# A change to a kernel

A Trainium2 kernel in raw Bass. Each change is traced through the code before it is run; then its result is given, and at the end why.

## The inputs

From the reference program:

~~~python
D_MODEL = 1024
BATCH = 1
SEQ = 512
DEPTH = 2
DEC_BATCH = 8
DEC_SEQ = 1
PAST_LEN = 2048
PAGE_SIZE = 128
N_A_LAYERS = DEPTH // 2
N_B_LAYERS = DEPTH - N_A_LAYERS
D_FF = 2816
HG_HEADS = 8
HG_DK = D_MODEL // HG_HEADS
HG_DV = D_MODEL // HG_HEADS
HG_CHUNK = 64
MLA_HEADS = 8
QK_NOPE = 128
QK_ROPE = 64
V_HEAD = 128
KV_RANK = 256
Q_RANK = 384
ROPE_THETA = 10000.0
Q_BLOCK = 128
EPS = 1e-6
SM_SCALE = (QK_NOPE + QK_ROPE) ** -0.5
kernel_name = 'hgrn2_mla_yoco_macaron_step'
_drawn_inputs = setup_inputs
def setup_inputs(seed: int = 0) -> dict:
    key = jax.random.key(seed)
    ks = iter(jax.random.split(key, 40))
    D = D_MODEL
    n_pages = PAST_LEN // PAGE_SIZE
    n_pool = (DEC_BATCH * n_pages * 5) // 4
    def nrm(shape, scale):
        return scale * jax.random.normal(next(ks), shape, jnp.float32)
    def gain(shape):
        return 1.0 + nrm(shape, 0.02)
    page_table = jax.random.permutation(next(ks), n_pool)[: DEC_BATCH * n_pages]
    page_table = page_table.reshape(DEC_BATCH, n_pages).astype(jnp.int32)
    return {
        'x_prompt': nrm((BATCH, SEQ, D), 1.0),
        'x_sample': nrm((DEC_BATCH, DEC_SEQ, D), 1.0),
        'c_prompt': nrm((BATCH, D), 1.0),
        'c_sample': nrm((DEC_BATCH, D), 1.0),
        'state_hgrn': nrm((N_A_LAYERS, DEC_BATCH, HG_HEADS, HG_DK, HG_DV), 0.5),
        'cache_ckv': nrm((n_pool, PAGE_SIZE, KV_RANK), 1.0),
        'cache_krope': nrm((n_pool, PAGE_SIZE, QK_ROPE), 1.0),
        'page_table': page_table,
        'w_ada': nrm((DEPTH, D, 9 * D), 0.5 * D ** -0.5),
        'b_ada': nrm((DEPTH, 9 * D), 0.02),
        'g_norm': gain((DEPTH, 3, D)),
        'w_ffn_gu': nrm((DEPTH, 2, D, 2 * D_FF), D ** -0.5),
        'w_ffn_down': nrm((DEPTH, 2, D_FF, D), D_FF ** -0.5),
        'hg_w_in': nrm((N_A_LAYERS, D, 4 * D), D ** -0.5),
        'hg_lb': nrm((N_A_LAYERS + 1, D), 0.5),
        'hg_g_out': gain((N_A_LAYERS, D)),
        'hg_w_out': nrm((N_A_LAYERS, D, D), D ** -0.5),
        'kv_w_ada': nrm((D, 2 * D), 0.5 * D ** -0.5),
        'kv_b_ada': nrm((2 * D,), 0.02),
        'kv_g_norm': gain((D,)),
        'kv_w_down': nrm((D, KV_RANK + QK_ROPE), D ** -0.5),
        'kv_g_latent': gain((KV_RANK,)),
        'kv_w_uk': nrm((KV_RANK, MLA_HEADS, QK_NOPE), KV_RANK ** -0.5),
        'kv_w_uv': nrm((KV_RANK, MLA_HEADS, V_HEAD), KV_RANK ** -0.5),
        'q_w_down': nrm((N_B_LAYERS, D, Q_RANK), D ** -0.5),
        'q_g_norm': gain((N_B_LAYERS, Q_RANK)),
        'q_w_up': nrm((N_B_LAYERS, Q_RANK, MLA_HEADS, QK_NOPE + QK_ROPE), Q_RANK ** -0.5),
        'attn_w_out': nrm((N_B_LAYERS, MLA_HEADS * V_HEAD, D), (MLA_HEADS * V_HEAD) ** -0.5),
        'g_final': gain((D,)),
    }
def setup_inputs(seed=0):
    import zlib
    import numpy as np
    out = dict(_drawn_inputs(seed))
    spreads = {}
    factors = {'cache_ckv': 5.157,
     'cache_krope': 8.0,
     'g_norm': 3.114,
     'hg_g_out': 8.0,
     'kv_g_norm': 8.438,
     'kv_g_latent': 8.012,
     'q_g_norm': 8.0,
     'g_final': 2.732,
     'kv_b_ada': 2.759}
    for name, (base, spread) in spreads.items():
        noise = np.random.default_rng([zlib.crc32(name.encode()), seed]).standard_normal(out[name].shape)
        drawn = base * np.exp(spread * noise) if base else spread * noise
        out[name] = __import__('jax').numpy.asarray(drawn.astype(out[name].dtype))
    for name, factor in factors.items():
        out[name] = (out[name] * factor).astype(out[name].dtype)
    return out
~~~

## The kernel

This version passes the check below. Parts that the changes do not touch are left out, as marked.

~~~python
from contextlib import ExitStack, contextmanager
import concourse.bass as bass
from concourse import mybir
F32 = mybir.dt.float32
F32R = mybir.dt.float32r
U32 = mybir.dt.uint32
I32 = mybir.dt.int32
ALU = mybir.AluOpType
ACT = mybir.ActivationFunctionType
AX_X = mybir.AxisListType.X
P = 128
D = 1024
KD = D // P
# ... lines 14 to 16 left out
HT = NT // 2
DFF = 2816
MF = DFF // P
MFA = 12
MFB = MF - MFA
H = 8
KV = 256
RK = KV // P
RQ = 384
QK = RQ // P
ROPE = 64
PAST = 2048
PAGE = 128
NPG = PAST // PAGE
SEQS = 1 + NS
# ... lines 32 to 37 stand in the diff
ADA_L = 9 * D // ADA_W
C_L0, C_KV, C_L1 = 0, 72, 88
# ... lines 40 to 42 left out
NEG = -3.0e38
K_ID, K_ROT, K_CAUS, K_COMB, K_NEW, K_END = 0, 128, 256, 384, 400, 464
# ... lines 45 to 51 stand in the diff
    def add(self, key, by=1):
        self.n[key] = self.n.get(key, 0) + by
    def at(self, key, extra=0, times=1):
        v = self.n.get(key, 0) * times + extra
# ... lines 56 to 66 stand in the diff
            step = self.n[k] - before.get(k, 0)
            assert step == per.get(k, 0), (k, step, per.get(k, 0))
            self.n[k] = before.get(k, 0) + count * step
        self.per = {}
def hgrn_events(project):
    t = (lambda a, n: [("tiles", a, n)]) if project else (lambda a, n: [])
    ada = (lambda j: [("ada", j, 0)]) if project else (lambda j: [])
    comb = (lambda j: [("comb", j, 0)]) if project else (lambda j: [])
# ... lines 75 to 83 left out
def build(nc, a, y_prompt, y_sample, st_prompt, st_sample, ckv_prompt, kr_prompt, ckv_sample, kr_sample):
    ctx = ExitStack()
    with ctx:
        at = [(nc.sbuf_base + 63) // 64 * 64]
        def place(name, shape, dt=F32, where=None):
            words = 1
            for s in shape[1:]:
                words *= s
            off = at[0] if where is None else where
            if where is None:
                at[0] += (4 * words + 63) // 64 * 64
            return nc.alloc_sbuf_tensor_at(name, list(shape), dt, offset=off)
        def group(first, *parts):
            out, off = [], first
            for name, shape, dt in parts:
                words = 1
# ... lines 100 to 104 left out
        def sem(name):
            return ctx.enter_context(nc.semaphore(name))
# ... lines 107 to 115 stand in the diff
        amod = place("amod", [P, KD, SEQS])
        gate = place("gate", [P, KD * SEQS])
        sc18 = place("sc18", [P, KD, 2 * SEQS], F32R)
# ... lines 119 to 122 left out
        comb = cst[0:2 * SEQS, K_COMB:K_COMB + SEQS]
# ... lines 124 to 165 left out
        (qz, qc_hi, qc_lo, qn, qrz, qr, kn, vh, ukt), e8 = group(
            ar, ("qz", [P, QK, NT], F32), ("qc_hi", [P, QK, NT], F32R), ("qc_lo", [P, QK, NT], F32R),
            ("qn", [P, 2, NT], F32), ("qrz", [P, NT], F32), ("qr", [P, 2, NT], F32), ("kn", [P, 2, NP], F32),
            ("vh", [P, 4, 2 * P], F32), ("ukt", [P, 2, RK, P], F32))
# ... lines 170 to 183 left out
        ps = ctx.enter_context(nc.psum_tensor("ps", [P, 8, 512], F32))
        pair = [ps[:, 2 * b:2 * b + 2, 0:HT] for b in range(3)]
# ... lines 186 to 191 left out
        landed = [sem(f"weights_landed{r}") for r in range(RAW)]
        hi_done = sem("hi_half_written")
        split_done = sem("lo_half_written")
        slot_used = sem("slot_multiplied")
# ... lines 196 to 205 left out
        chain = sem("vector_step")
# ... lines 207 to 212 left out
        gate_done = sem("gate_chunk_multiplied")
# ... lines 214 to 236 left out
        z_done = sem("latent_chunk_multiplied")
# ... lines 238 to 292 left out
        def _(sp):
            T = Tally()
            def slot(loads):
# ... lines 296 to 304 stand in the diff
                def loads(w):
                    d = w[:, 0:kn * width].rearrange("p (k n) -> p k n", k=kn)
                    return [(d[:, 0:h, :], view[:, k0:k0 + h, bass.ds(col, width)]),
                            (d[:, h:kn, :], view[:, k0 + h:k0 + kn, bass.ds(col, width)])]
                return slot(loads)
            def gate_up(view, m):
                def loads(w):
                    d = w.rearrange("p (k g n) -> p k g n", k=KD, g=2)
                    return [(d[:, :, g, :], view[:, :, g, bass.ds(m * P, P)]) for g in range(2)]
# ... lines 314 to 324 left out
            def ffn(l, j, ada=None):
                for m0, mn, kn in ((0, MFA, MFA // 2), (MFA, MFB, MFB // 2)):
                    if ada is not None:
                        view, first = ada
                        with T.loop(sp, mn // 2, {"slot": 4}) as i:
                            for q in range(2):
                                gate_up(gu_v[l, j], i * 2 + (m0 + q))
                                columns(view, i * (2 * ADA_W) + (first + m0 + q) * ADA_W, ADA_W)
                    else:
                        with T.loop(sp, mn // 4, {"slot": 4}) as i:
                            for q in range(4):
                                gate_up(gu_v[l, j], i * 4 + (m0 + q))
                        for q in range(mn // 4 * 4, mn):
                            gate_up(gu_v[l, j], m0 + q)
                    with T.loop(sp, 2, {"slot": 4}) as i:
                        for q in range(2):
                            for s in range(2):
                                columns(dn_v[l, j], i * 512 + q * 256, 256, m0 + s * kn, kn)
            def hgrn_project(h):
                def loads(w, g0=0):
                    d = w.rearrange("p (k g n) -> p k g n", k=KD, g=2)
                    return [(d[:, :, g, :], hg_v[:, :, g0 + g, bass.ds(h * P, P)]) for g in range(2)]
# ... lines 347 to 368 left out
            for hp in range(4):
                def loads(w, hp=hp):
                    d = w[:, 0:QK * 384].rearrange("p (k n) -> p k n", k=QK)
                    out = []
                    for s in range(2):
                        out.append((d[:, :, s * P:(s + 1) * P], qu_v[:, :, 2 * hp + s, 0:P]))
                        out.append((d[:, :, 256 + s * ROPE:256 + (s + 1) * ROPE], qu_v[:, :, 2 * hp + s, P:P + ROPE]))
                    return out
# ... lines 377 to 401 left out
        def _(pool):
# ... lines 403 to 468 left out
                pool.wait_ge(nat_out[j], 64)
                pool.wait_ge(y_out[j], 32)
# ... lines 471 to 482 stand in the diff
                    pe.matmul(out[:, t, :], wh, xh[:, c], start=start, stop=False)
# ... lines 484 to 495 stand in the diff
            def ada():
# ... lines 497 to 507 stand in the diff
            def ada_comb():
                pe.wait_ge(rows_copied, T.at("ada"))
                if T.n.get("comb", 0) or T.i is not None:
                    pe.wait_ge(mods_added, T.at("comb"))
# ... lines 512 to 529 left out
            def sum_squares(n, out=2):
# ... lines 531 to 535 left out
                    mm.then_inc(stats_done, 1)
                T.add("sq", n)
# ... lines 538 to 546 stand in the diff
                chunk(pair[1], hi, lo, P, hn_hi, hn_lo, KD).then_inc(slot_used, 1)
                if fresh:
                    T.add("hn", KD)
                T.add("up")
                T.add("slot")
            def down(kn):
                with T.loop(pe, 2, {"slot": 4, "res": 4}):
# ... lines 554 to 560 stand in the diff
                                for k in range(kn):
                                    c = slice(m * P, (m + 1) * P)
                                    mm = tile(pair[m], hi[:, k, c], lo[:, k, c], hid_hi[:, s * kn + k, :],
                                              hid_lo[:, s * kn + k, :], s == 0 and k == 0, s == 1 and k == kn - 1)
                                if s == 1 and m == 0:
                                    mm.then_inc(res_done, 1)
                            mm.then_inc(slot_used, 1)
                            T.add("slot")
                        T.add("res", 2)
            def ffn(with_ada):
                for half, mn in ((0, MFA), (1, MFB)):
                    pe.wait_ge(x_upd, T.at("res", 2))
                    by_hand = 2 if with_ada else mn % 4 or 4
                    for m in range(by_hand):
                        hidden(half == 0 and m == 0, with_ada and (half or m))
                        if with_ada:
                            ada()
                    if with_ada:
                        with T.loop(pe, (mn - 2) // 2, {"slot": 4, "up": 2, "ada": 2, "comb": 2}):
                            for q in range(2):
                                hidden(False, True)
                                ada()
                    else:
                        with T.loop(pe, (mn - by_hand) // 4, {"slot": 4, "up": 4}):
                            for q in range(4):
                                hidden()
                    T.add("hid", mn)
                    pe.wait_ge(hid_done, T.at("hid"))
                    down(mn // 2)
                if with_ada:
                    ada_comb()
# ... lines 592 to 601 stand in the diff
                    T.add("slot")
                    T.add("res", 2)
            def hgrn_step(events, q, first):
# ... lines 605 to 610 left out
                for kind, j, n in events:
                    if kind == "tiles":
                        for idx in range(j, j + n):
                            c, k = divmod(idx, KD)
# ... lines 615 to 633 stand in the diff
                            mm = tile(pair[c % 2], hi[:, k, col:col + P], lo[:, k, col:col + P], hn_hi[:, k, :],
                                      hn_lo[:, k, :], k == 0, k == 7)
                            if k == 7:
                                mm.then_inc(slot_used if c % 2 else proj_mid, 1)
# ... lines 638 to 740 left out
            per = {"slot": 8, "ada": 4, "comb": 4, "proj": 2, "att": 30, "att0": 15, "att1": 15, "level": 16, "head": 2}
# ... lines 742 to 747 left out
            out_projection(True)
            sum_squares(KD)
# ... lines 750 to 762 stand in the diff
            pe.wait_ge(z_read, 2)
            sum_squares(RK, 1)
# ... lines 765 to 767 left out
            mm.then_inc(z_done, 1)
# ... lines 769 to 778 left out
            sum_squares(KD)
            ffn(False)
# ... lines 781 to 791 stand in the diff
                T.add("slot")
            pe.wait_ge(z_read, 5)
            sum_squares(QK, 1)
# ... lines 795 to 801 stand in the diff
                if hp:
                    pe.wait_ge(o_read, 2 * hp)
                chunk(pair[1], hi, lo, P, qc_hi, qc_lo, QK).then_inc(q_done, 1)
                pe.wait_ge(q_copied, 6 * hp + 1)
                chunk(pair[0], hi, lo, 2 * P, qc_hi, qc_lo, QK).then_inc(slot_used, 1)
                T.add("slot")
                pe.wait_ge(q_copied, 6 * hp + 3)
                for t in range(2):
# ... lines 810 to 816 stand in the diff
                        pe.matmul(ps[:, s, :], wh, ck_hi[:, r, 0:NP], start=(r == 0), stop=False)
# ... lines 818 to 838 left out
                mm.then_inc(slot_used, 1)
                T.add("slot")
                pe.matmul(ps[0:ROPE, 4 + b, 4 * NS:5 * NS], ident[:, ROPE:P], qr[:, 1, NP:NT], start=True, stop=True
                          ).then_inc(att_done[b], 1)
# ... lines 843 to 849 stand in the diff
                        th, tl = ck_hi[:, r, c * P:(c + 1) * P], ck_lo[:, r, c * P:(c + 1) * P]
                        pe.matmul(o, th, hi[:, r, :], start=(r == 0), stop=False)
                        pe.matmul(o, tl, hi[:, r, :], start=False, stop=False)
                        mm = pe.matmul(o, th, lo[:, r, :], start=False, stop=(r == 1))
                mm.then_inc(slot_used, 1)
# ... lines 855 to 887 left out
            per = {"seq": 2, "seq0": 1, "seq1": 1, "ct": 8}
            with T.loop(pe, NS // 2, per):
                for q in range(2):
# ... lines 891 to 940 left out
                    for r in range(RK):
                        mm = pe.transpose(ps[:, 7, r * H:(r + 1) * H], ol[:, r * P:(r + 1) * P], ident[0:H, 0:H])
                    mm.then_inc(olt_done, 1)
# ... lines 944 to 950 stand in the diff
                for r in range(RK):
                    wh, wl = hi[:, r, h * P:(h + 1) * P], lo[:, r, h * P:(h + 1) * P]
# ... lines 953 to 955 left out
            mm.then_inc(slot_used, 1)
# ... lines 957 to 973 left out
        def _(act):
            T = Tally()
            def split_hi():
# ... lines 977 to 992 stand in the diff
                act.wait_ge(slot_used, T.at("slot", 1))
                if T.n.get("ada", 0):
                    act.wait_ge(comb_done, T.at("ada"))
                act.activation(rows[:], ps[0:2 * SEQS, 6, 0:ADA_W], ACT.Copy).then_inc(rows_copied, 1)
                T.add("slot")
                T.add("ada")
# ... lines 999 to 1008 left out
            def squares(n, source):
                for c in range(n):
                    src = source(c)
                    if T.n.get("sq", 0) + c >= 2:
                        act.wait_ge(stats_done, T.at("sq", c - 1))
                    act.activation(sq[:, c % 2, :], src, ACT.Square).then_inc(sq_done, 1)
# ... lines 1015 to 1019 left out
            def x_chunk(first):
                def source(c):
                    if first:
                        act.wait_ge(x_placed, KD + 1)
                    else:
                        act.wait_ge(x_upd, T.at("res", 3 + c - KD))
# ... lines 1026 to 1038 left out
            def hidden():
                split_hi()
                act.wait_ge(gate_done, T.at("up", 1))
                if T.n.get("up", 0) >= 2:
                    act.wait_ge(up_read, T.at("up"))
# ... lines 1044 to 1076 stand in the diff
                    split_hi()
                    T.add("slot")
                T.add("res", KD)
            def hgrn_step(events, q, h):
# ... lines 1081 to 1085 left out
                for kind, j, n in events:
                    if kind == "tiles":
                        if j % 16 == 0:
                            split_hi()
                        for c in range(4):
                            if not j < 8 * (c + 1) <= j + n:
                                continue
                            if c == 0:
                                act.wait_ge(proj_mid, T.at("proj", 1, 2))
                                act.activation(two(sgq[:]), pair[0], ACT.Sigmoid).then_inc(act_part, 1)
                            elif c == 1:
                                act.wait_ge(slot_used, T.at("slot", 1))
                                act.activation(two(s1[:]), pair[1], ACT.Sigmoid)
                                act.activation(two(s2[:]), pair[1], ACT.Sigmoid, scale=-1.0).then_inc(f_read, 1)
                                T.add("slot")
                            elif c == 2:
                                act.wait_ge(proj_mid, T.at("proj", 2, 2))
                                act.activation(two(vv[:, 1 - q, :]), pair[0], ACT.Copy).then_inc(i_read, 1)
# ... lines 1104 to 1110 left out
                    elif kind == "vt":
                        src, done, count, read = att()
                        act.wait_ge(done, count)
                        act.activation(vn[:].rearrange("p c k -> p (c k)"), src, ACT.Copy).then_inc(read, 1)
                    elif kind == "kt":
                        src, done, count, read = att()
                        act.wait_ge(done, count)
                        act.activation(kn_n[:].rearrange("p c k -> p (c k)"), src, ACT.Copy).then_inc(read, 1)
                    elif kind == "outer":
                        src, done, count, read = att()
# ... lines 1121 to 1126 left out
                    elif kind == "out":
                        src, done, count, read = att()
                        act.wait_ge(done, count)
                        act.activation(og[:, bass.ds(h, 1), 0:NP], src.unsqueeze(1), ACT.Copy).then_inc(read, 1)
                    elif kind == "outs":
                        src, done, count, read = att()
# ... lines 1133 to 1160 left out
                T.add("hnd", H)
            act.sem_inc(gate_read, 1)
# ... lines 1163 to 1169 stand in the diff
            act.activation(bias[:, 0:C_L1], ps[:, 5, 128:128 + C_L1], ACT.Copy).then_inc(start_c, 1)
            act.activation(bias[:, C_L1:NMOD], ps[:, 5, 256:256 + NMOD - C_L1], ACT.Copy).then_inc(start_c, 1)
# ... lines 1172 to 1180 left out
            per = {"slot": 8, "split": 8, "ada": 4, "proj": 2, "att": 30, "att0": 15, "att1": 15, "head": 2}
# ... lines 1182 to 1192 left out
            act.wait_ge(z_done, 1)
            act.activation(two(z[:, 0, :]), pair[0], ACT.Copy).then_inc(z_read, 1)
            act.wait_ge(slot_used, T.at("slot", 1))
            act.activation(two(z[:, 1, :]), pair[1], ACT.Copy).then_inc(z_read, 1)
# ... lines 1197 to 1204 left out
            for t in range(5):
# ... lines 1206 to 1209 left out
                dst = nat[:, t % 2, :] if t < 4 else ckn[:]
# ... lines 1211 to 1232 left out
            for hp in range(4):
# ... lines 1234 to 1248 left out
                src, done, count, read = att()
# ... lines 1250 to 1259 left out
                for u in range(9):
                    if u < 8:
                        w = 8 * hp + u
                        n = (u % 4 + 1) * P
                        src, done, count, read = att()
# ... lines 1265 to 1273 left out
            per = {"seq": 2, "ct": 8}
            with T.loop(act, NS // 2, per):
                for q in range(2):
                    def copy_pages(g):
                        b = 4 * (g % 2)
                        act.wait_ge(ct_t, T.at("ct", g + 1))
                        act.activation(cts[g % 2][:, 0:2, :], ps[:, b:b + 2, :], ACT.Copy).then_inc(ct_copied_a, 1)
# ... lines 1281 to 1297 left out
                    act.activation(pts[:, 0:NPG, :].rearrange("p a h -> p (a h)"), ps[:, 7, 0:NPG * H], ACT.Copy)
                    act.activation(pts[0:NS, NPG, :], ps[0:NS, 7, NPG * H:(NPG + 1) * H], ACT.Copy).then_inc(pts_copied, 1)
                    T.add("seq")
# ... lines 1301 to 1307 stand in the diff
                t, half = divmod(w, 2)
                act.wait_ge(y_t, w + 1)
                if t in (2, 3) and half == 0:
                    act.wait_ge(y_out[t % 2], 16)
                n = P if t < 4 else NS
                dst = ynat[:, t % 2, half * 512:(half + 1) * 512] if t < 4 else yns[:, half * 512:(half + 1) * 512]
                act.activation(dst, ps[0:n, 4 + w % 4, :], ACT.Copy).then_inc(y_copied, 1)
        @block.vector
        def _(dve):
            T = Tally()
            def link(ins):
                ins.then_inc(chain, 1)
                T.add("chain")
                dve.wait_ge(chain, T.at("chain"))
            def split_lo():
# ... lines 1323 to 1333 stand in the diff
                dve.tensor_tensor(mods[:, bass.ds(col, 2), :], ps[:, 7, 0:2 * SEQS].rearrange("p (c s) -> p c s", c=2),
                                  bias[:, bass.ds(col, 2)].unsqueeze(2).broadcast_to([P, 2, SEQS]), ALU.add
                                  ).then_inc(mods_added, 1)
                T.add("comb")
            def ada(col):
                split_lo()
                T.add("slot")
                add_mods(col)
# ... lines 1342 to 1356 left out
            def norm(base, gain, gate_base, factor):
                dve.wait_ge(mods_added, T.at("comb"))
# ... lines 1359 to 1383 left out
            def hidden(m, col=None):
                split_lo()
                if col is not None:
                    add_mods(col)
                dve.wait_ge(slot_used, T.at("slot", 1))
                dve.wait_ge(gate_read, T.at("up", 2))
                if T.n.get("up", 0):
                    dve.wait_ge(hid_done, T.at("up"))
                dve.tensor_tensor(two(hf[:]), pair[1], two(sg[:, T.n.get("up", 0) % 2, :]), ALU.mult).then_inc(up_read, 1)
                dve.wait_ge(up_read, T.at("up", 2))
                split_act(hf[:].unsqueeze(1), hid_hi[:, bass.ds(m, 1), :], hid_lo[:, bass.ds(m, 1), :], hid_done)
                T.add("up")
                T.add("slot")
            def residual(c, m):
                if m == 0:
                    dve.wait_ge(res_done, T.at("res", 1))
                else:
                    dve.wait_ge(slot_used, T.at("slot", 1))
                xc = x[:, bass.ds(c, 1), :]
                g0 = gate[:, bass.ds(c * SEQS, 1)]
                link(dve.tensor_tensor(t9[:, m, 0:NS], pair[m][:, 1, HT - NS:HT], gate[:, bass.ds(c * SEQS + 1, NS)],
                                       ALU.mult))
                for lo, hi, t in ((0, HT, 0), (HT, NP, 1)):
                    dve.scalar_tensor_tensor(xc[:, :, lo:hi], pair[m][:, t, 0:hi - lo].unsqueeze(1), g0,
# ... lines 1408 to 1454 stand in the diff
                for s in range(4):
                    split_lo()
# ... lines 1457 to 1460 left out
            def hgrn_step(events, q, h, hnext, ada_cols):
# ... lines 1462 to 1466 left out
                for kind, j, n in events:
                    if kind == "tiles":
                        if j % 16 == 0:
                            split_lo()
                        for c in range(4):
                            if not j < 8 * (c + 1) <= j + n:
                                continue
                            if c == 0:
                                dve.wait_ge(act_part, T.at("proj", 1, 2))
                                dve.tensor_tensor(two(qs[:, 1 - q, :]), pair[0], two(sgq[:]), ALU.mult).then_inc(q_read, 1)
# ... lines 1477 to 1493 left out
                    elif kind == "level":
                        src, done, count, read = att()
# ... lines 1496 to 1516 left out
                    elif kind == "state":
                        src, done, count, read = att()
# ... lines 1519 to 1529 left out
                    elif kind == "outer":
                        src, done, count, read = att()
# ... lines 1532 to 1571 left out
            dve.sem_inc(ss_done, 1)
            dve.sem_inc(ct_copied_d, 2)
# ... lines 1574 to 1580 stand in the diff
            scv = scf[:]
            link(dve.tensor_copy(sc18[:, :, 0:SEQS], scv))
            dve.tensor_tensor(sc18[:, :, SEQS:], scv, sc18[:, :, 0:SEQS], ALU.subtract).then_inc(sc_done, 1)
# ... lines 1584 to 1598 left out
            per = {"slot": 8, "split": 8, "comb": 4, "proj": 2, "att": 30, "att0": 15, "att1": 15, "head": 2,
# ... lines 1600 to 1644 left out
            for hp in range(4):
# ... lines 1646 to 1660 left out
                src, done, count, read = att()
# ... lines 1662 to 1669 left out
                for u in range(9):
                    if u < 8:
                        w = 8 * hp + u
                        t = u % 4
                        src, done, count, read = att()
# ... lines 1675 to 1697 left out
            per = {"seq": 2, "ct": 8, "chain": 8}
            with T.loop(dve, NS // 2, per) as i:
                for q in range(2):
# ... lines 1701 to 1703 left out
                    dve.tensor_copy(qsamp[0:ROPE, q, RK, :].unsqueeze(1), qrs[:, bass.ds(seq, 1), :]).then_inc(qs_ready, 1)
# ... lines 1705 to 1725 left out
            dve.wait_ge(slot_used, T.at("slot", 1))
            T.add("slot")
            heads = ps[:, 0, 0:H * NS].rearrange("p (h s) -> p h s", h=H)
            link(dve.tensor_copy(hn_hi[:, :, NP:NT], heads))
# ... lines 1730 to 1736 stand in the diff
                dve.scalar_tensor_tensor(yt[:, c, :], x[:, c, :], vec[:, V_FINAL + c:V_FINAL + c + 1], rstd[:],
                                         ALU.mult, ALU.mult).then_inc(y_done, 1)
# ... lines 1739 to 1744 left out
def _tables():
# ... lines 1746 to 1748 left out
    half = ROPE // 2
# ... lines 1750 to 1784 left out
~~~

## The check

Each version is built for the chip and then run in the instruction-level simulator with its race detector on. The run must end, and the outputs must be finite and agree with the reference within bounds. A version can fail by a data race, a semaphore race, a deadlock, NaN or inf, wrong values, a read of memory that it has not written, or a refusal by the build. The simulator fills memory that was never written with NaN and refuses most reads of bytes that still belong to an earlier tile.

## Change 1, to the kernel above

~~~diff
--- before.py
+++ after.py
@@ -32,6 +32,7 @@
 EPS = 1e-6
 SM_SCALE = (P + ROPE) ** -0.5
 RAW = 4
+AHEAD = 2
 SLOT = 2048
 LAND = 64
 ADA_W = 256
@@ -45,7 +46,16 @@
 ADA_FIRST = 14
 ADA_FFN = MF
 ADA_TAIL = ADA_L - ADA_FFN - H
-SLOTS = 2 * ADA_L + H + 4 * (MF + 16) + 2 * H + 2 + 2 + 12 + 1 + 2 * 4
+def _stream():
+    def ffn(with_ada):
+        out = []
+        for mn in (MFA, MFB):
+            out += [SLOT] * (mn * (2 if with_ada else 1)) + [mn // 2 * 256] * 8
+        return out
+    return ([SLOT] * ADA_FIRST + ffn(True) + [SLOT] * (4 * H + ADA_TAIL + 4) + ffn(True) + [SLOT, KD * P] + ffn(False)
+            + [SLOT, KD * P] + [QK * 384, RK * 256, RK * 256] * 4 + [RK * D] + [SLOT] * 4 + ffn(False))
+STREAM = _stream()
+SLOTS = len(STREAM)
 class Tally:
     def __init__(self):
         self.n, self.per, self.i = {}, {}, None
@@ -56,11 +66,15 @@
         if self.i is not None and self.per.get(key, 0):
             return self.i * (self.per[key] * times) + v
         return v
+    def words(self, k):
+        passes = range(self.count if self.i is not None else 1)
+        assert len({STREAM[k + n * self.per.get("split", 0)] for n in passes}) == 1, k
+        return STREAM[k]
     @contextmanager
     def loop(self, eng, count, per):
         before = dict(self.n)
         with eng.Fori(0, count) as i:
-            self.i, self.per = i, per
+            self.i, self.per, self.count = i, per, count
             yield i
         self.i = None
         for k in list(self.n):
@@ -107,9 +121,9 @@
         x = place("x", [P, KD, NT])
         hn_hi = place("hn_hi", [P, KD, NT], F32R)
         hn_lo = place("hn_lo", [P, KD, NT], F32R)
-        raw = place("raw", [P, RAW, SLOT])
-        w_hi = place("w_hi", [P, 2, SLOT], F32R)
-        w_lo = place("w_lo", [P, 2, SLOT], F32R)
+        raw = [place(f"raw{r}", [P, SLOT]) for r in range(RAW)]
+        w_lo = [place(f"w_lo{r}", [P, SLOT], F32R, at[0] - 4 * SLOT * (RAW - r)) for r in range(RAW)]
+        w_hi = place("w_hi", [P, RAW, SLOT], F32R)
         mods = place("mods", [P, NMOD, SEQS])
         bias = place("bias", [P, NMOD])
         vec = place("vec", [P, NVEC])
@@ -296,9 +310,9 @@
                 k = T.n.get("slot", 0)
                 r = k % RAW
                 if k >= RAW:
-                    sp.wait_ge(split_done, T.at("slot", 2 - 2 * RAW, 2))
-                for dst, src in loads(raw[:, r, :]):
-                    sp.dma_start(dst, src).then_inc(landed[r], LAND // len(loads(raw[:, r, :])))
+                    sp.wait_ge(slot_used, T.at("slot", 1 - RAW))
+                for dst, src in loads(raw[r][:]):
+                    sp.dma_start(dst, src).then_inc(landed[r], LAND // len(loads(raw[r][:])))
                 T.add("slot")
             def columns(view, col, width, k0=0, kn=KD):
                 h = (kn + 1) // 2
@@ -471,12 +485,12 @@
         @block.tensor
         def _(pe):
             T = Tally()
-            def halves(n=2):
-                pe.wait_ge(split_done, T.at("slot", n, 2))
+            def split():
+                pe.wait_ge(split_done, T.at("slot", 1))
             def slabs(kn, width):
-                b = T.n.get("slot", 0) % 2
+                b = T.n.get("slot", 0) % RAW
                 return (w_hi[:, b, 0:kn * width].rearrange("p (k n) -> p k n", k=kn),
-                        w_lo[:, b, 0:kn * width].rearrange("p (k n) -> p k n", k=kn))
+                        w_lo[b][:, 0:kn * width].rearrange("p (k n) -> p k n", k=kn))
             def tile(out, wh, wl, xh, xl, start, stop):
                 for t in range(2):
                     c = slice(t * HT, (t + 1) * HT)
@@ -484,12 +498,10 @@
                     pe.matmul(out[:, t, :], wh, xl[:, c], start=False, stop=False)
                     mm = pe.matmul(out[:, t, :], wl, xh[:, c], start=False, stop=stop)
                 return mm
-            def chunk(out, hi, lo, col, xh, xl, kn, fresh=False, two_halves=False):
+            def chunk(out, hi, lo, col, xh, xl, kn, fresh=False):
                 for k in range(kn):
                     if fresh:
                         pe.wait_ge(hn_done, T.at("hn", k + 1))
-                    if two_halves and k == 4:
-                        halves(2)
                     mm = tile(out, hi[:, k, col:col + P], lo[:, k, col:col + P], xh[:, k, :], xl[:, k, :],
                               k == 0, k == kn - 1)
                 return mm
@@ -497,11 +509,10 @@
                 hi, lo = slabs(KD, ADA_W)
                 if T.n.get("ada", 0) or T.i is not None:
                     pe.wait_ge(rows_copied, T.at("ada"))
-                for half in range(2):
-                    halves(1 + half)
-                    for k in range(4 * half, 4 * half + 4):
-                        pe.matmul(ps[0:18, 6, 0:ADA_W], sc18[:, k, :], hi[:, k, :], start=(k == 0), stop=False)
-                        mm = pe.matmul(ps[0:18, 6, 0:ADA_W], sc18[:, k, :], lo[:, k, :], start=False, stop=(k == 7))
+                split()
+                for k in range(KD):
+                    pe.matmul(ps[0:18, 6, 0:ADA_W], sc18[:, k, :], hi[:, k, :], start=(k == 0), stop=False)
+                    mm = pe.matmul(ps[0:18, 6, 0:ADA_W], sc18[:, k, :], lo[:, k, :], start=False, stop=(k == 7))
                 mm.then_inc(slot_used, 1)
                 T.add("slot")
                 T.add("ada")
@@ -538,9 +549,9 @@
                 T.add("root")
             def hidden(fresh=False, combine=False):
                 hi, lo = slabs(KD, 2 * P)
-                halves(1)
+                split()
                 pe.wait_ge(gate_read, T.at("up", 1))
-                chunk(pair[0], hi, lo, 0, hn_hi, hn_lo, KD, fresh, True).then_inc(gate_done, 1)
+                chunk(pair[0], hi, lo, 0, hn_hi, hn_lo, KD, fresh).then_inc(gate_done, 1)
                 if combine:
                     ada_comb()
                 pe.wait_ge(up_read, T.at("up", 1))
@@ -554,7 +565,7 @@
                     for q in range(2):
                         for s in range(2):
                             hi, lo = slabs(kn, 256)
-                            halves()
+                            split()
                             for m in range(2):
                                 if s == 0:
                                     pe.wait_ge(x_upd, T.at("res", m + 1))
@@ -592,10 +603,10 @@
             def out_projection(fresh):
                 for s in range(4):
                     hi, lo = slabs(KD, 256)
-                    halves(1)
+                    split()
                     for m in range(2):
                         pe.wait_ge(x_upd, T.at("res", m + 1))
-                        mm = chunk(pair[m], hi, lo, m * P, hn_hi, hn_lo, KD, fresh and s == 0 and m == 0, m == 0)
+                        mm = chunk(pair[m], hi, lo, m * P, hn_hi, hn_lo, KD, fresh and s == 0 and m == 0)
                         mm.then_inc(slot_used if m else res_done, 1)
                         if fresh and s == 0 and m == 0:
                             T.add("hn", KD)
@@ -615,19 +626,17 @@
                             hi, lo = slabs(KD, 2 * P)
                             if k == 0:
                                 if c == 0:
-                                    halves(1)
+                                    split()
                                     if not first:
                                         pe.wait_ge(i_read, T.at("proj"))
                                 elif c == 1:
                                     if not first:
                                         pe.wait_ge(g_read, T.at("proj"))
                                 elif c == 2:
-                                    halves(1)
+                                    split()
                                     pe.wait_ge(q_read, T.at("proj", 1))
                                 else:
                                     pe.wait_ge(f_read, T.at("proj", 1))
-                            if k == 4 and c % 2 == 0:
-                                halves(2)
                             if first and c == 0:
                                 pe.wait_ge(hn_done, T.at("hn", k + 1))
                             col = (c % 2) * P
@@ -750,13 +759,13 @@
             ffn(True)
             sum_squares(KD)
             hi, lo = slabs(KD, 256)
-            halves(1)
+            split()
             for m in range(2):
-                chunk(pair[m], hi, lo, m * P, hn_hi, hn_lo, KD, m == 0, m == 0).then_inc(slot_used if m else z_done, 1)
+                chunk(pair[m], hi, lo, m * P, hn_hi, hn_lo, KD, m == 0).then_inc(slot_used if m else z_done, 1)
             T.add("hn", KD)
             T.add("slot")
             hi, lo = slabs(KD, P)
-            halves()
+            split()
             pe.wait_ge(z_read, 1)
             chunk(pair[0], hi, lo, 0, hn_hi, hn_lo, KD).then_inc(slot_used, 1)
             T.add("slot")
@@ -781,11 +790,11 @@
             sum_squares(KD)
             for s, n in ((0, 2), (1, 1)):
                 hi, lo = slabs(KD, 256 if s == 0 else P)
-                halves(1 if s == 0 else 2)
+                split()
                 for m in range(n):
                     if s:
                         pe.wait_ge(z_read, 4)
-                    mm = chunk(pair[m], hi, lo, m * P, hn_hi, hn_lo, KD, s == 0 and m == 0, s == 0 and m == 0)
+                    mm = chunk(pair[m], hi, lo, m * P, hn_hi, hn_lo, KD, s == 0 and m == 0)
                     mm.then_inc(slot_used if m == n - 1 else z_done, 1)
                     if s == 0 and m == 0:
                         T.add("hn", KD)
@@ -795,7 +804,7 @@
             pe.wait_ge(lat_done, 2)
             for hp in range(4):
                 hi, lo = slabs(QK, 384)
-                halves()
+                split()
                 if hp:
                     pe.wait_ge(o_read, 2 * hp - 1)
                 chunk(pair[0], hi, lo, 0, qc_hi, qc_lo, QK).then_inc(q_done, 1)
@@ -810,7 +819,7 @@
                     mm = pe.matmul(pair[1][:, t, :], rot, qrz[:, t * HT:(t + 1) * HT], start=True, stop=True)
                 mm.then_inc(q_done, 1)
                 hi, lo = slabs(RK, 256)
-                halves()
+                split()
                 for s in range(2):
                     for r in range(RK):
                         wh, wl = hi[:, r, s * P:(s + 1) * P], lo[:, r, s * P:(s + 1) * P]
@@ -843,7 +852,7 @@
                 T.add("att")
                 T.add(f"att{b}")
                 hi, lo = slabs(RK, 256)
-                halves()
+                split()
                 for c in range(4):
                     o = ps[:, 2 + c // 2, (c % 2) * 256:(c % 2) * 256 + 256]
                     for r in range(RK):
@@ -944,7 +953,7 @@
                     T.add("seq")
                     T.add(f"seq{q}")
             pe.wait_ge(olsplit, 1)
-            halves()
+            split()
             hi, lo = slabs(RK, D)
             for h in range(H):
                 o = ps[:, 0, h * NS:(h + 1) * NS]
@@ -977,16 +986,13 @@
                 k = T.n.get("split", 0)
                 if k == SLOTS:
                     return
-                r, b = k % RAW, k % 2
+                r = k % RAW
                 turns = LAND * (k // RAW + 1)
                 if T.i is not None:
                     turns = T.i * (LAND * T.per["split"] // RAW) + turns
                 act.wait_ge(landed[r], turns)
-                if k >= 2:
-                    act.wait_ge(slot_used, T.at("split", -1))
-                for half in range(2):
-                    c = slice(half * SLOT // 2, (half + 1) * SLOT // 2)
-                    act.activation(w_hi[:, b, c], raw[:, r, c], ACT.Copy).then_inc(hi_done, 1)
+                n = T.words(k)
+                act.activation(w_hi[:, r, 0:n], raw[r][:, 0:n], ACT.Copy).then_inc(hi_done, 1)
                 T.add("split")
             def ada():
                 split_hi()
@@ -1044,33 +1050,24 @@
                 act.activation(two(sg[:, T.n.get("up", 0) % 2, :]), pair[0], ACT.Silu).then_inc(gate_read, 1)
                 T.add("up")
                 T.add("slot")
-            def down(last=False):
-                if last:
-                    for _ in range(8):
-                        split_hi()
-                    T.add("slot", 8)
-                else:
-                    with T.loop(act, 2, {"slot": 4, "split": 4}):
-                        for _ in range(4):
-                            split_hi()
-                            T.add("slot")
-            def ffn(with_ada, last=False):
+            def ffn(with_ada):
                 for half, mn in ((0, MFA), (1, MFB)):
-                    by_hand = 2 if with_ada else mn % 4 or 4
+                    by_hand = 2 if with_ada else mn
                     for m in range(by_hand):
                         hidden()
                         if with_ada:
                             ada()
                     if with_ada:
-                        with T.loop(act, (mn - 2) // 2, {"slot": 4, "split": 4, "up": 2, "ada": 2}):
+                        with T.loop(act, (mn - 4) // 2, {"slot": 4, "split": 4, "up": 2, "ada": 2}):
                             for q in range(2):
                                 hidden()
                                 ada()
-                    else:
-                        with T.loop(act, (mn - by_hand) // 4, {"slot": 4, "split": 4, "up": 4}):
-                            for q in range(4):
-                                hidden()
-                    down(last and half == 1)
+                        for m in range(2):
+                            hidden()
+                            ada()
+                    for _ in range(8):
+                        split_hi()
+                        T.add("slot")
                 T.add("res", 2 * KD)
             def out_projection():
                 for _ in range(4):
@@ -1163,7 +1160,8 @@
             act.sem_inc(ct_copied_a, 2)
             for j in range(2):
                 act.sem_inc(att_read[j], 1)
-            split_hi()
+            for _ in range(AHEAD):
+                split_hi()
             act.wait_ge(start_t, 1)
             act.activation(scf[:].rearrange("p k s -> p (k s)"), ps[:, 4, 0:KD * SEQS], ACT.Silu).then_inc(start_c, 1)
             act.activation(vec[:], ps[:, 5, 0:NVEC], ACT.Copy).then_inc(start_c, 1)
@@ -1301,7 +1299,7 @@
             T.add("slot")
             out_projection()
             norm(C_L1 + 48)
-            ffn(False, True)
+            ffn(False)
             squares(KD, x_chunk(False))
             take_root(KD)
             for w in range(10):
@@ -1323,11 +1321,10 @@
                 k = T.n.get("split", 0)
                 if k == SLOTS:
                     return
-                r, b = k % RAW, k % 2
-                for half in range(2):
-                    c = slice(half * SLOT // 2, (half + 1) * SLOT // 2)
-                    dve.wait_ge(hi_done, T.at("split", half + 1, 2))
-                    dve.tensor_tensor(w_lo[:, b, c], raw[:, r, c], w_hi[:, b, c], ALU.subtract).then_inc(split_done, 1)
+                r = k % RAW
+                dve.wait_ge(hi_done, T.at("split", 1))
+                n = T.words(k)
+                dve.tensor_tensor(w_lo[r][:, 0:n], raw[r][:, 0:n], w_hi[:, r, 0:n], ALU.subtract).then_inc(split_done, 1)
                 T.add("split")
             def add_mods(col):
                 dve.wait_ge(comb_done, T.at("comb", 1))
@@ -1408,47 +1405,39 @@
                                              xc[:, :, lo:hi], ALU.mult, ALU.add)
                 dve.tensor_tensor(xc[:, :, NP:NT], xc[:, :, NP:NT], t9[:, m, 0:NS].unsqueeze(1), ALU.add
                                   ).then_inc(x_upd, 1)
-            def down(last=False):
-                def body(i):
-                    for q in range(2):
-                        split_lo()
-                        T.add("slot")
-                        split_lo()
+            def down():
+                for c in range(0, KD, 2):
+                    split_lo()
+                    T.add("slot")
+                    split_lo()
+                    for m in range(2):
+                        residual(c + m, m)
+                    T.add("slot")
+                    T.add("res")
+            def ffn(col=None):
+                done = 0
+                def with_ada(m):
+                    hidden(m, col + 2 * (done - 1) if done else None)
+                    split_lo()
+                    T.add("slot")
+                for half, mn in ((0, MFA), (1, MFB)):
+                    if col is None:
+                        for m in range(mn):
+                            hidden(m)
+                    else:
                         for m in range(2):
-                            residual(i * 4 + (2 * q + m), m)
-                        T.add("slot")
-                        T.add("res")
-                if last:
-                    for i in range(2):
-                        body(i)
-                else:
-                    with T.loop(dve, 2, {"slot": 4, "split": 4, "res": 2, "chain": 4}) as i:
-                        body(i)
-            def ffn(col=None, last=False):
-                done = 0
-                for half, mn in ((0, MFA), (1, MFB)):
-                    by_hand = 2 if col is not None else mn % 4 or 4
-                    for m in range(by_hand):
-                        if col is not None:
-                            pending = col + 2 * (done - 1) if done else None
-                            hidden(m, pending)
-                            split_lo()
-                            T.add("slot")
+                            with_ada(m)
                             done += 1
-                        else:
-                            hidden(m)
-                    if col is not None:
-                        with T.loop(dve, (mn - 2) // 2, {"slot": 4, "split": 4, "up": 2, "comb": 2, "chain": 2}) as i:
+                        with T.loop(dve, (mn - 4) // 2, {"slot": 4, "split": 4, "up": 2, "comb": 2, "chain": 2}) as i:
                             for q in range(2):
                                 hidden(i * 2 + (2 + q), i * 4 + (col + 2 * (done - 1 + q)))
                                 split_lo()
                                 T.add("slot")
-                        done += mn - 2
-                    else:
-                        with T.loop(dve, (mn - by_hand) // 4, {"slot": 4, "split": 4, "up": 4, "chain": 4}) as i:
-                            for q in range(4):
-                                hidden(i * 4 + (by_hand + q))
-                    down(last and half == 1)
+                        done += mn - 4
+                        for m in range(mn - 2, mn):
+                            with_ada(m)
+                            done += 1
+                    down()
                 if col is not None:
                     add_mods(col + 2 * (done - 1))
             def out_projection():
@@ -1574,7 +1563,8 @@
             dve.sem_inc(ols_done, 1)
             dve.memset(ones[:], 1.0)
             dve.memset(eps[:], EPS)
-            split_lo()
+            for _ in range(AHEAD):
+                split_lo()
             dve.wait_ge(s_in, 16 * 13)
             dve.tensor_copy(ident_r[:], ident)
             dve.wait_ge(start_c, 1)
@@ -1730,7 +1720,7 @@
             dve.tensor_tensor(hn_lo[:, :, NP:NT], heads, hn_hi[:, :, NP:NT], ALU.subtract).then_inc(os_split, 1)
             out_projection()
             norm(C_L1 + 48, V_NORM + 40, C_L1 + 64, 0.5)
-            ffn(last=True)
+            ffn()
             dve.wait_ge(root_done, T.at("root", 1))
             link(dve.reciprocal(rstd[:], root[:]))
             for c in range(KD):
~~~

### Trace

1. Hunks in order.
   - Constants: `AHEAD = 2`; `SLOTS` becomes `len(STREAM)`, a list of words per slot.
   - `Tally` gains `words` and `count`.
   - Memory: `raw` becomes four tensors, `w_lo` four tensors placed over them, `w_hi` four slots.
   - SP: the load waits on `slot_used` instead of `split_done`.
   - PE: `halves` becomes `split`, the slab index is mod 4, and `two_halves` goes.
   - ACT: `split_hi` writes one piece of n words, its `slot_used` wait is gone, ffn is partly unrolled, and two splits are made at the start.
   - DVE: `split_lo` works over `raw`, `down` and ffn are unrolled, and two splits are made at the start.

2. Does `STREAM` have the old length? `ADA_L` = 9*1024/256 = 36 and `ADA_TAIL` = 36-22-8 = 6. Old: 72+8+152+16+2+2+12+1+8 = 273. New: `ffn(True)` = 24+8+20+8 = 60 and `ffn(False)` = 12+8+10+8 = 38. The sum is 14+60+42+60+2+38+2+12+1+4+38 = 273. Equal.

3. Do the word counts sit at the right positions? PE order after the HGRN part is `out_projection(True)`, `ffn(True)`, latent `slabs(KD, 256)` then `slabs(KD, P)`, `ffn(False)`, the q slots at 256 then P, and four times (`slabs(QK, 384)`, `slabs(RK, 256)`, `slabs(RK, 256)`). Then come `slabs(RK, D)`, the output projection and the last ffn.
   `STREAM` lists 2048, 1024, ffn, 2048, 1024, then (1152, 512, 512)*4, 2048, 4*2048, ffn. These agree.
   Down slots: SP loads `kn` = 6 or 5 by 256, which is 1536 or 1280, and `mn // 2 * 256` gives the same. The run before the second `ffn(True)` is all 2048, so its inner order cannot matter. PE never reads past n in a slot.

4. Memory: the raws take 4*8192 bytes each starting on a multiple of 64, so `at[0] - 4 * SLOT * (RAW - r)` is exactly `raw[r]` (r=0: end-32768; r=3: end-8192). With `where` given, `at` does not move. The old total was 32+16+16 = 64 KiB; the new one is 32+32 = 64 KiB. There is no growth.

5. Is the in-place subtraction sound? `dve.tensor_tensor(w_lo[r][:, 0:n], raw[r][:, 0:n], w_hi[:, r, 0:n], ALU.subtract)` writes each word at the address it reads. The operands are 4 bytes wide, and the Trainium skill's VectorE page gives fp32 `tensor_tensor` the 1x mode only. The halves split of a two-port mode, which that page warns about for partial overlap, therefore cannot arise, and the overlap here is exact. ACT must have finished reading `raw[r]` first: `dve.wait_ge(hi_done, T.at("split", 1))` now asks for k+1, with one increment per slot. Closed.

6. Can the load of slot k overwrite bytes that PE still reads as `w_lo[r]`? `sp.wait_ge(slot_used, T.at("slot", 1 - RAW))` at k=4 asks for 1, so slot 0 has been multiplied; at k=20 it asks for 17, so slot 16. The increment rides on the last matmul of a slot, and the Trainium skill's TensorE page says matmuls complete in program order. The DVE write of slot k-4 precedes it through `split_done` and PE's `split()`. Closed.

7. The removed wait on ACT, `act.wait_ge(slot_used, T.at("split", -1))`, guarded `w_hi`. Now slot r of `w_hi` was last read by slot k-4. ACT waits on `landed[r]` at 64*(k//4+1), which is reached only after SP issued load k, itself behind `slot_used` >= k-3. The chain of PE, SP, DMA, ACT orders the reuse. All 64 per turn must arrive and the next load on that ring comes four slots later, so no partial count can satisfy it. Closed.

8. PE side: `split()` asks `split_done` >= slot+1. It stands in ada, hidden, down per slot, output projection, the hgrn tiles at c=0 and c=2, the latent slots, q, the three slots per head pair, and the slot of `slabs(RK, D)`. The slab index `T.n["slot"] % RAW` is a build-time number, so a looped slot must keep its residue: the printed PE loops with slots advance 4 or 8 per trip. Closed.

9. Do loops on ACT and DVE see one word count per instruction? First `ffn(True)` starts at slot 14. By hand, slots 14 to 17 split 16 to 19. The loop has (12-4)//2 = 4 trips over slots 18 to 33, splitting 20 to 35; the 2048 entries run to 37. The by-hand tail at 34 to 37 splits 36 to 39, where 38 and 39 are 1536. Down at 38 to 45 splits 40 to 47. The second half loops 3 trips, splitting 52 to 63 within 46 to 65. The second `ffn(True)` starts at 116, the same shifted by 102. HGRN splits stay among 2048 entries. With four trips fewer the old count would have met 38 in the last pass; the tail prevents that. The assertion in `words` holds.

10. DVE column arithmetic: `done` is read by the closure at call time. In half 0, m=1 uses col+0; the loop's first trip uses col+2 and its last, i=3 and q=1, uses 12+col+4 = col+16; then `done` = 10 gives col+18 and col+20. Half 1 opens at col+22, the next is col+24, and the loop starts at col+26. `add_mods(col + 2 * (done - 1))` ends at col+42. No gap. `down` gives residual chunks 0..7.

11. Could running two ahead deadlock? At slot s, ACT splits s+2, which needs slot s-2 used. The old code at the same place needed slot s-1 used, so that part is weaker. SP's condition for s+2 is also slot s-2. In DVE `down`, the second `split_lo` of a pair handles s+3 before the residuals of s and s+1, and so needs s-1 used; that rests on residuals already issued. At the start slots 0 to 3 load without a wait, and two splits need only slots 0 and 1.

12. At the end, 273 slot calls plus two initial ones reach `k == SLOTS`, so the last two return. They fall in `down`, now unrolled on both engines, so no loop count is upset. Loads and other DMAs in the omitted SP lines are not visible, nor is any omitted use of `raw`, `hi_done` or `split_done`; nothing printed conflicts.

13. No fault was found. The riskiest access is the DMA into `raw[r]`, whose bytes are PE's `w_lo[r]`. It is closed by `sp.wait_ge(slot_used, T.at("slot", 1 - RAW))`, and the same wait protects `w_hi` through `landed`. The forecast is that the version passes.

Verdict before the run: it passes the check (chance of passing: 87 in 100).

### Result

The version passed the check.

## Why change 1 passed

A near version read memory that it had not written, or went out of bounds:

~~~text
RuntimeError: Attempt to read data for sbuf tensor raw2_54 (id: 11) accessed memory that's potentially conflicting with
  - w_lo2_58 (line 96, 
~~~

From that version to this one (the hunks that bear on the fault; 4 others are left out):

~~~diff
--- before.py
+++ after.py
@@ -47,5 +47,14 @@
 ADA_FFN = MF
 ADA_TAIL = ADA_L - ADA_FFN - H
-SLOTS = 2 * ADA_L + H + 4 * (MF + 16) + 2 * H + 2 + 2 + 12 + 1 + 2 * 4
+def _stream():
+    def ffn(with_ada):
+        out = []
+        for mn in (MFA, MFB):
+            out += [SLOT] * (mn * (2 if with_ada else 1)) + [mn // 2 * 256] * 8
+        return out
+    return ([SLOT] * ADA_FIRST + ffn(True) + [SLOT] * (4 * H + ADA_TAIL + 4) + ffn(True) + [SLOT, KD * P] + ffn(False)
+            + [SLOT, KD * P] + [QK * 384, RK * 256, RK * 256] * 4 + [RK * D] + [SLOT] * 4 + ffn(False))
+STREAM = _stream()
+SLOTS = len(STREAM)
 class Tally:
     def __init__(self):
@@ -58,9 +67,13 @@
             return self.i * (self.per[key] * times) + v
         return v
+    def words(self, k):
+        passes = range(self.count if self.i is not None else 1)
+        assert len({STREAM[k + n * self.per.get("split", 0)] for n in passes}) == 1, k
+        return STREAM[k]
     @contextmanager
     def loop(self, eng, count, per):
         before = dict(self.n)
         with eng.Fori(0, count) as i:
-            self.i, self.per = i, per
+            self.i, self.per, self.count = i, per, count
             yield i
         self.i = None
@@ -979,5 +992,6 @@
                     turns = T.i * (LAND * T.per["split"] // RAW) + turns
                 act.wait_ge(landed[r], turns)
-                act.activation(w_hi[:, r, :], raw[r][:], ACT.Copy).then_inc(hi_done, 1)
+                n = T.words(k)
+                act.activation(w_hi[:, r, 0:n], raw[r][:, 0:n], ACT.Copy).then_inc(hi_done, 1)
                 T.add("split")
             def ada():
@@ -1055,13 +1059,14 @@
                             ada()
                     if with_ada:
-                        with T.loop(act, (mn - 2) // 2, {"slot": 4, "split": 4, "up": 2, "ada": 2}):
+                        with T.loop(act, (mn - 4) // 2, {"slot": 4, "split": 4, "up": 2, "ada": 2}):
                             for q in range(2):
                                 hidden()
                                 ada()
-                    else:
-                        with T.loop(act, (mn - by_hand) // 4, {"slot": 4, "split": 4, "up": 4}):
-                            for q in range(4):
-                                hidden()
-                    down(last and half == 1)
+                        for m in range(2):
+                            hidden()
+                            ada()
+                    for _ in range(8):
+                        split_hi()
+                        T.add("slot")
                 T.add("res", 2 * KD)
             def out_projection():
@@ -1319,5 +1324,6 @@
                 r = k % RAW
                 dve.wait_ge(hi_done, T.at("split", 1))
-                dve.tensor_tensor(w_lo[r][:], raw[r][:], w_hi[:, r, :], ALU.subtract).then_inc(split_done, 1)
+                n = T.words(k)
+                dve.tensor_tensor(w_lo[r][:, 0:n], raw[r][:, 0:n], w_hi[:, r, 0:n], ALU.subtract).then_inc(split_done, 1)
                 T.add("split")
             def add_mods(col):
~~~

The easiest place to break is the tail of a slot that the load fills only partly. `raw[r]` and `w_lo[r]` are one set of bytes under two names. A 2048-word load takes back the whole slot, but a 1536-word load leaves words 1536 to 2047 as the previous `w_lo[r]`.

The first short slot is 38 (14 full slots, then 24), and 38 % 4 = 2. The near version reads `raw[r][:]` there; its message names a read of `raw2_54` conflicting with `w_lo2_58`. The message gives no slot number, so slot 38 is likely, but its remainder fits the name.

`act.activation(w_hi[:, r, 0:n], raw[r][:, 0:n], ACT.Copy)` and the matching DVE line stop at n from `STREAM`, exactly what the load wrote. The assertion in `words` keeps n equal over all passes of a loop.

The kernel before the change read all of `raw[:, r, c]` too. `raw` had its own bytes there, so the tail was older raw data, written under that name and never multiplied.

The deciding rule, that the simulator refuses most reads of bytes belonging to another tile, comes from the check's text and the message. Whether the stale tail would matter on a chip was not run; the printed matmuls do not use it.

The trace in hindsight. The forecast was right. Steps 3 and 9 decided it: the lengths agree with the loads (6*256 = 1536, 5*256 = 1280), and no looped split mixes lengths. Neither says why n must bound the ACT and DVE reads: of the reads, step 3 tests only that "PE never reads past n in a slot", and the alias of the leftover tail is never raised. Step 13 names the DMA reuse as the riskiest access instead.

Step 9 is false in "With four trips fewer the old count would have met 38": the old loop had (12-2)//2 = 5 trips against 4, one more, which with two splits made at the start would split 20 to 39. The other counts recompute. Step 1 is loose where it says that ffn is unrolled on DVE: only the ffn without ada is, and the one with ada keeps a loop of `(mn - 4) // 2` trips, as step 9 assumes. Step 12 left omitted uses of `raw` and the semaphores open; the pass settles that for the simulator.

To carry over. When a load buffer is made to share bytes with the result computed from it, check that every read under the load's name stops at the words the latest load wrote, above all at the first load shorter than the slot.
